# A change to a kernel

A Trainium2 kernel in raw Bass. Each change is traced through the code before it is run; then its result is given, and at the end why.

## The inputs

From the reference program:

~~~python
D_MODEL = 1024
BATCH = 1
SEQ = 256
DEPTH = 4
N_MIXERS = 3
PLE_DIM = 256
D_FF = 2816
EPS = 1e-6
HG_HEADS = 8
HG_DK = D_MODEL // HG_HEADS
HG_DV = D_MODEL // HG_HEADS
HG_CHUNK = 64
ML_HEADS = 4
ML_DQK = D_MODEL // 2 // ML_HEADS
ML_DV = D_MODEL // ML_HEADS
ML_CHUNK = 64
ML_GATE_CAP = 15.0
SW_HEADS = 16
SW_KV_HEADS = 4
SW_GROUP = SW_HEADS // SW_KV_HEADS
SW_HD = 64
WINDOW = 128
SW_BLOCK = 128
N_A = (DEPTH + 2) // 3
N_B = (DEPTH + 1) // 3
N_C = DEPTH // 3
DEPTH_2 = 1
HEAD_DIM = 64
BRANCH_WIDTH = D_MODEL // 2
A_GROUPS = ((128, 1), (512, 4), (2048, 16))
A_HEADS = BRANCH_WIDTH // HEAD_DIM
B_HEADS = BRANCH_WIDTH // HEAD_DIM
B_KV_HEADS = B_HEADS // 4
M_HEADS = 4
M_HEAD_DIM = BRANCH_WIDTH // M_HEADS
N_MEM = 256
GRID_W = 64
ROPE_THETA = 10000.0
Q_BLOCK = 128
NORM_EPS = 1e-6
NEG_INF = -1e30
N_BRANCHES = 3
A_QKV = 3 * len(A_GROUPS) * A_HEADS * HEAD_DIM
B_Q = B_HEADS * HEAD_DIM
B_KV = B_KV_HEADS * HEAD_DIM
M_Q = M_HEADS * M_HEAD_DIM
def setup_inputs(seed=0):
    out = dict(first_inputs(seed))
    for name, value in second_inputs(seed + 1).items():
        if name != "x":
            out[name + "_2"] = value
    return out
def setup_inputs(seed=0):
    import zlib
    import numpy as np
    out = dict(_drawn_inputs(seed))
    spreads = {}
    factors = {'hg_g_norm': 3.362,
     'ml_norm': 6.156,
     'sw_q_norm': 8.0,
     'sw_k_norm': 8.0,
     'sw_sinks': 117.573,
     'b_merge_2': 3.172,
     'q_norm_2': 3.883,
     'k_norm_2': 14.668,
     'g_mem_2': 9.524,
     'w_br_a_2': 3.67,
     'g_post_2': 5.481}
    for name, (base, spread) in spreads.items():
        noise = np.random.default_rng([zlib.crc32(name.encode()), seed]).standard_normal(out[name].shape)
        drawn = base * np.exp(spread * noise) if base else spread * noise
        out[name] = __import__('jax').numpy.asarray(drawn.astype(out[name].dtype))
    for name, factor in factors.items():
        out[name] = (out[name] * factor).astype(out[name].dtype)
    return out
~~~

## The kernel

This version passes the check below. Parts that the changes do not touch are left out, as marked.

~~~python
from contextlib import ExitStack
import numpy as np
import concourse.bass as bass
from concourse import mybir
F32 = mybir.dt.float32
F32R = mybir.dt.float32r
U8 = mybir.dt.uint8
ALU = mybir.AluOpType
ACT = mybir.ActivationFunctionType
AX_X = mybir.AxisListType.X
P = 128
T = 256
TB = T // P
D_MODEL = 1024
KC = D_MODEL // P
# ... lines 16 to 35 left out
UNIT = 2048
RAW = 4
SPLIT = 3
ROUND = 4
BANKS = 4
# ... lines 41 to 52 left out
    for kind, _ in phases:
# ... lines 54 to 126 left out
    for half in range(2):
# ... lines 128 to 181 left out
def constants():
    p = np.arange(P)
    ident = np.eye(P, dtype=np.float32)
    ones = np.ones((P, P), np.float32)
    halves = (p[:, None] // HD == p[None, :] // HD).astype(np.float32)
    causal = (p[:, None] <= p[None, :]).astype(np.float32)
    rot = np.zeros((P, P), np.float32)
# ... lines 189 to 244 left out
def build(nc, phases, x_t, p_t, mem_t, weights, smalls_d, c_common, c_levels, c_swa, c_second, out):
    begin = starts(phases)
    NU = begin[-1]["units"]
    with ExitStack() as ctx:
# ... lines 249 to 264 left out
        S = sb("scratch", [P, 18176])
        ps = ctx.enter_context(nc.psum_tensor("ps", [P, 8, 512], F32))
        eps = sb("eps", [P, 1])
        EPSB = eps[:, 0:1]
        ident, ones, halves, causal, rot, rot32 = (common[:, i * P:(i + 1) * P] for i in range(6))
# ... lines 270 to 273 left out
        def chunks(at, n, t=T):
# ... lines 275 to 283 left out
        x_updated = sem("x_updated")
        xg_ready = sem("xg_ready")
        squares_ready = sem("squares_ready")
        square_sum = sem("square_sum")
        sums_ready = sem("sums_ready")
        rstd_ready = sem("rstd_ready")
# ... lines 290 to 295 left out
        p_loaded = sem("p_loaded")
# ... lines 297 to 303 left out
        act_chain = sem("act_chain")
# ... lines 305 to 309 left out
        def at(i, what):
            return begin[i].get(what, 0)
# ... lines 312 to 316 left out
        def bank(e, ring=BANKS):
            return ps[:, e % ring, :]
        def norm_bank(i):
            return bank(at(i, "banks") + 3) if phases[i][0] == "ple" else ps[:, 7, :]
# ... lines 321 to 328 left out
        SQ = chunks(0, KC)
        SQ_SUM = S[:, UNIT:UNIT + T]
# ... lines 331 to 359 left out
        SW_BIAS = S[:, 7 * UNIT:7 * UNIT + 256]
        SE_QM, SE_KM = chunks(0, 4), chunks(1024, 4)
        SE_VM = S[:, 2048:3072].rearrange("p (b f) -> p b f", b=TB)
        SE_QB, SE_KB = chunks(3072, 4), chunks(4096, 2)
        SE_VB = S[:, 4608:4864].rearrange("p (b f) -> p b f", b=TB)
# ... lines 365 to 371 stand in the diff
        SE_Z = chunks(13568, 2)
        SE_P, SE_PT = S[:, 14080:15104], S[:, 15104:16128]
        SE_GATE = SE_X
        SE_MERGED, SE_Y, SE_YSQ = chunks(0, KC), chunks(2048, KC), chunks(5 * UNIT, KC)
        SE_YR = S[:, 4 * UNIT:4 * UNIT + T]
        SE_CONST = S[:, 16128:18176]
# ... lines 378 to 413 left out
        def dilated_groups(half):
            out = []
            QA, KA, VA = SE_A[half]
            for hp in range(2):
                for n in range(TB):
                    g = dict(slots=2, width=512, k0=0, scale=HD ** -0.5, scores=[], values=[], masked=True, hp=hp, n=n)
                    own_block = slice(n * P, (n + 1) * P)
                    for a, col, keys in ((0, 0, slice(0, T)), (1, 256, own_block), (2, 384, own_block)):
                        for h in range(2):
                            r, c = head_half(h), 2 * a + hp
                            g["scores"].append((512 * h + col, keys.stop - keys.start, QA[r, c, own_block], KA[r, c, keys]))
                    for h in range(2):
                        d = (2 * hp + h) * HD
                        vs = [(VA[:, b, a * 256 + d:a * 256 + d + HD], 4 * h + block_)
                              for a, b, block_ in ((0, 0, 0), (0, 1, 1), (1, n, 2), (2, n, 3))]
                        g["values"].append((head_half(h), 0, vs))
                    out.append(g)
            return out
# ... lines 432 to 437 left out
        def new_sems(tag, names):
            return {n: sem(f"{tag}_{n}") for n in names.split()}
        ATT = "scores bias exp probs turned pt out taken"
        own = []
        for i, (kind, _) in enumerate(phases):
# ... lines 443 to 449 stand in the diff
        def att_before(i, stage=0):
            g = 2 * SW_KV * sum(k == "sw" for k, _ in phases[:i])
            return g + sum((2, 4, 4, 4)[:stage])
# ... lines 453 to 457 left out
        def _(sp):
# ... lines 459 to 476 left out
        def _(pool):
# ... lines 478 to 480 left out
            pool.wait_ge(x_updated, KC)
            pool.dma_start(LEVELS_IN, c_levels).then_inc(consts_loaded, 16)
            pool.dma_start(SE_CONST, c_second).then_inc(second_consts, 16)
            for i, (kind, layer) in enumerate(phases):
                if kind == "ple":
                    pool.wait_ge(x_updated, KC * i)
                    pool.dma_start(PLE_P, p_t[layer]).then_inc(p_loaded, 16)
# ... lines 488 to 495 left out
        def _(pe):
# ... lines 497 to 501 left out
            def project(n, e, a, operand_ready=None, by=1, dn=0, de=0, ring=BANKS, besides={}):
                pe.wait_ge(weights_split, n + 1 + dn)
                pe.wait_ge(bank_read, e + 1 + BANKS - ring + de)
                for k in range(KC):
                    if k in besides:
                        besides[k]()
                    if operand_ready:
                        pe.wait_ge(operand_ready[0], operand_ready[1] + k // by + 1)
                    for half in range(2):
                        wc = slice(k * 256 + half * P, k * 256 + (half + 1) * P)
                        for j, (l, r) in enumerate(passes(n % SPLIT, a, k, wc, slice(0, T), True)):
                            last = nc.tensor.matmul(bank(e, ring)[:, half * T:(half + 1) * T], l, r,
                                                    start=(k == 0 and j == 0 and half == 0),
                                                    stop=(k == KC - 1 and j == 2), skip_group_check=True)
                last.then_inc(weights_used, 1)
# ... lines 517 to 542 left out
            def norm_sums(i):
                if i == 0:
                    pe.wait_ge(consts_loaded, 16)
# ... lines 546 to 551 stand in the diff
                    return
                nc.tensor.matmul(norm_bank(i)[:, 0:T], ones, SQ_SUM, start=True, stop=True).then_inc(sums_ready, 1)
            def token_columns(i):
                pe.wait_ge(rstd_ready, i + 1)
                for b in range(TB):
                    last = nc.tensor.matmul(norm_bank(i)[:, 256 + b:257 + b], rstd[0:1, b * P:(b + 1) * P],
                                            ones[0:1, 0:1], start=True, stop=True)
                last.then_inc(rcol_sums, 1)
            def ffn(i):
                n0, e0, h0 = at(i, "units"), at(i, "banks"), at(i, "hidden")
                x0 = KC * i
# ... lines 563 to 567 left out
                pe.wait_ge(rstd_ready, i + 1)
# ... lines 569 to 579 left out
                project(n0 + 3 * s - 1, e0 + 2 * s, XG)
                project(n0 + 3 * s, e0 + 2 * s + 1, XG)
                down(s - 1, n0 + 3 * s + 1)
                down(s, n0 + 3 * s + 2)
            def ple(i):
# ... lines 585 to 594 stand in the diff
                project(n0, e0, XG, (xg_ready, KC * i))
                project(n0 + 1, e0 + 1, XG)
                norm_sums(i)
                project(n0 + 2, e0 + 2, XG)
                token_columns(i)
                project(n0 + 3, e0 + 3, XG)
# ... lines 601 to 740 left out
            def group_steps(g0, groups):
                def scores(g):
                    if g >= len(groups):
                        return
                    pe.wait_ge(att["exp"], g0 + g)
                    if "ready" in groups[g]:
                        pe.wait_ge(*groups[g]["ready"])
                    for col, n, q, k in groups[g]["scores"]:
                        last = nc.tensor.matmul(ps[:, 3 + col // 512, col % 512:col % 512 + n], q, k, start=True, stop=True)
                    last.then_inc(att["scores"], 1)
# ... lines 751 to 773 left out
            def attention(g0, groups, bufs, read="exp", late=False):
                PR, PT = bufs
                def scores(g):
                    if g >= len(groups):
                        return
                    if g >= 2:
                        pe.wait_ge(att[read], g0 + g - 1)
                    if "ready" in groups[g]:
                        pe.wait_ge(*groups[g]["ready"])
                    for at_, n, q, k in groups[g]["scores"]:
                        at_ += 1024 * (g % 2)
                        last = nc.tensor.matmul(ps[:, at_ // 512, at_ % 512:at_ % 512 + n], q, k, start=True, stop=True)
                    last.then_inc(att["scores"], 1)
# ... lines 787 to 817 left out
            def sw(i):
                m = own[i]
                n0, e0 = at(i, "units"), at(i, "banks")
                def sums(p):
                    pe.wait_ge(m["sq"], p + 1)
                    nc.tensor.matmul(ps[:, 4 + p % 4, :], halves,
                                     SW_SQ[:, 2 * (p % 4):2 * (p % 4) + 2].rearrange("p c t -> p (c t)"),
                                     start=True, stop=True).then_inc(m["sums"], 1)
# ... lines 826 to 831 left out
                pe.wait_ge(m["rs"], 4)
# ... lines 833 to 838 left out
                attention(att_before(i), groups, ATT_SW, read="bias")
                w_out(i, n0 + 7, e0 + 7)
            def banks_clear(g):
                for what in ("bias", "exp", "pt", "taken"):
                    pe.wait_ge(att[what], g)
            def second(i):
# ... lines 845 to 854 stand in the diff
                                            start=True, stop=True)
                last.then_inc(m["memcols"], 1)
                project_tokens(n0 + 2, e0 + 2, MO)
                token_columns(i)
                project_tokens(n0 + 3, e0 + 3, MO)
                project(n0 + 4, e0 + 4, XG, (xg_ready, KC * i))
                for u in range(5, 8):
                    project(n0 + u, e0 + u, XG)
                for p in range(3):
                    pe.wait_ge(m["sq"], p + 1)
                    nc.tensor.matmul(ps[:, 5 + p, :], halves,
                                     SE_SQ[:, 2 * p:2 * p + 2].rearrange("p c t -> p (c t)"),
                                     start=True, stop=True).then_inc(m["sums"], 1)
                project(n0 + 8, e0 + 8, XG)
                project_tokens(n0 + 9, e0 + 9, XG)
                for p in range(3):
                    pe.wait_ge(m["x"], p + 1)
                    pair = (SE_QB[:, 2 * p:2 * p + 2] if p < 2 else SE_KB).rearrange("p c t -> p (c t)")
                    nc.tensor.matmul(ps[:, 5 + p, :], rot32, pair, start=True, stop=True).then_inc(m["rot"], 1)
# ... lines 874 to 877 left out
                for half in range(2):
                    u0 = 10 + 9 * half
                    groups = dilated_groups(0) if half else first
                    scores, turn, values = group_steps(att_before(i, 2 * half), groups)
                    def rotate(p):
                        r = 3 + 6 * half + p
                        pe.wait_ge(bank_read, e0 + u0 + p + 5)
                        if r > 3:
# ... lines 886 to 908 stand in the diff
                    turn(u)
                    scores(u + 1)
                banks_clear(att_before(i, 4))
                pe.wait_ge(bank_read, e0 + 34 + 4)
                n, e = n0 + 34, e0 + 34
                for br in range(3):
                    pe.wait_ge(m["mlo"], br + 1)
# ... lines 916 to 920 left out
                def square_sums(u):
                    if u == 0:
                        pe.wait_ge(m["merged"], 9)
                    pe.wait_ge(m["fsq"], u + 1)
# ... lines 925 to 931 left out
                square_sums(3).then_inc(m["fin"], 1)
            for i, (kind, _) in enumerate(phases):
                XG, MO = operands(i)
                {"ffn": ffn, "ple": ple, "hg": hg, "ml": ml, "sw": sw, "second": second}[kind](i)
        @block.scalar
        def _(act):
            def high(m, dm=0, turn=0):
                if m >= NU:
                    return
                act.wait_ge(raw_full[m % RAW], 16 * turn + 16 * (m // RAW + 1))
                if m >= SPLIT:
# ... lines 943 to 949 stand in the diff
                    besides()
                act.wait_ge(sums_ready, i + 1)
                sums = norm_bank(i)[:, 0:T]
                nc.scalar.activation(rstd[:], sums, ACT.Ln, bias=EPSB, scale=1.0 / D_MODEL).then_inc(act_chain, 1)
                chain[0] += 1
                act.wait_ge(act_chain, chain[0])
                nc.scalar.activation(rstd[:], rstd[:], ACT.Exp, scale=-0.5).then_inc(rstd_ready, 1)
            chain = [0]
            def link(ins):
                chain[0] += 1
                ins.then_inc(act_chain, 1)
                act.wait_ge(act_chain, chain[0])
            def ffn(i):
                n0, h0 = at(i, "units"), at(i, "hidden")
                norm(i, n0 + SPLIT)
                def up(j, n, dn=0, dh=0, turn=0, early=False):
                    act.wait_ge(up_scaled, h0 + j + 1 + dh)
                    nc.scalar.activation(FFN_T[:, 2 + j % 2], FFN_T[:, j % 2], ACT.Silu).then_inc(silu_ready, 1)
                    if not early:
                        high(n + SPLIT, dn, turn)
# ... lines 970 to 973 left out
                high(n0 + 4 + SPLIT)
# ... lines 975 to 980 stand in the diff
                        up(2 * s, n0 + 3 * s - 1, 3 * ROUND * it, 2 * ROUND * it, turn)
                        up(2 * s + 1, n0 + 3 * s, 3 * ROUND * it, 2 * ROUND * it, turn)
                        high(n0 + 3 * s + 1 + SPLIT, 3 * ROUND * it, turn)
# ... lines 984 to 986 left out
                high(n0 + 3 * s + 1 + SPLIT)
# ... lines 988 to 994 stand in the diff
                    act.wait_ge(bank_read, e0 + u + 5)
                    pair = PLE_T[:, 2 * u:2 * u + 2]
# ... lines 997 to 1005 stand in the diff
                        high(unit + u + SPLIT)
                    act.wait_ge(bank_read, e + u + 5)
                    pair = value[:, 2 * u:2 * u + 2]
                    nc.scalar.activation(pair, pair, func).then_inc(m["gate"], 1)
# ... lines 1010 to 1015 left out
            def hg(i):
                m = own[i]
                n0, e0 = at(i, "units"), at(i, "banks")
                if phases[i][1] > 0:
                    act.wait_ge(m["lbdiff"], 1)
                    nc.scalar.activation(tiny[:, 16:48], tiny[:, 16:48], ACT.Exp).then_inc(m["lbexp"], 1)
# ... lines 1022 to 1045 left out
                def gate(u):
# ... lines 1047 to 1119 left out
            def group_steps(g0, groups):
                def exps(g):
                    if g >= len(groups):
                        return
                    G = groups[g]
                    t = tiny[:, 32 * (g % 3):32 * (g % 3) + 32]
                    act.wait_ge(att["bias"], g0 + g + 1)
                    act.wait_ge(att["turned"], g0 + g)
                    scores = ps[:, 3:5, :].rearrange("p b t -> p (b t)")
                    for s in range(G["slots"]):
                        part = slice(s * G["width"], (s + 1) * G["width"])
                        p = SE_P[:, part]
                        last = nc.scalar.activation(p, p if "masked" in G else scores[:, part], ACT.Exp, bias=t[:, 4 + s:5 + s],
                                                    scale=G["scale"], accum_out=t[:, 8 + s:9 + s])
                    last.then_inc(att["exp"], 1)
                def copies(g):
                    if g >= len(groups):
                        return
                    act.wait_ge(att["turned"], g0 + g + 1)
                    act.wait_ge(att["out"], g0 + g)
                    nc.scalar.copy(SE_PT, ps[:, 5:7, :].rearrange("p b t -> p (b t)")).then_inc(att["pt"], 1)
                return exps, copies
            def attention(g0, groups, bufs, sinks=False, from_psum=False):
                PR, PT = bufs
                def exps(g):
                    if g == len(groups):
                        return
                    G = groups[g]
                    t = tiny[:, 32 * (g % 3):32 * (g % 3) + 32]
                    act.wait_ge(att["bias"], g0 + g + 1)
                    if from_psum and g >= len(PR):
                        act.wait_ge(att["turned"], g0 + g - len(PR) + 1)
                    if sinks:
                        nc.scalar.activation(t[:, 12:16], t[:, 12:16], ACT.Exp, scale=G["scale"])
                    for s in range(G["slots"]):
                        p = PR[g % len(PR)][:, s * G["width"] + G["k0"]:(s + 1) * G["width"]]
                        src = ps[:, 2 * (g % 2) + s // 2, (s % 2) * 256:(s % 2 + 1) * 256] if from_psum else p
                        last = nc.scalar.activation(p, src, ACT.Exp, bias=t[:, 4 + s:5 + s], scale=G["scale"],
                                                    accum_out=t[:, 8 + s:9 + s])
                    last.then_inc(att["exp"], 1)
# ... lines 1160 to 1171 left out
            def sw(i):
# ... lines 1173 to 1175 left out
                def roots(p0, p1):
                    for p in range(p0, p1):
                        act.wait_ge(m["sums"], p + 1)
# ... lines 1179 to 1182 left out
                    for p in range(p0, p1):
                        r = SW_SQ[:, 2 * (p % 4):2 * (p % 4) + 2]
                        nc.scalar.activation(r, r, ACT.Exp, scale=-0.5).then_inc(m["rs"], 1)
                for u in range(6):
# ... lines 1187 to 1189 left out
                    nc.scalar.activation(SW_SQ[:, 2 * (u % 4):2 * (u % 4) + 2], sw_pair(u),
                                         ACT.Square).then_inc(m["sq"], 1)
# ... lines 1192 to 1197 left out
                attention(att_before(i), quad_groups(SW_QK, SW_QK[:, 8:12], SW_V, SW_KV, True), ATT_SW, sinks=True)
                for u in range(4):
                    act.wait_ge(att["taken"], att_before(i) + 2 * u + 2)
                    nc.scalar.copy(mo_hi[:, 2 * u:2 * u + 2], SW_O[:, 2 * u:2 * u + 2]).then_inc(mo_high, 1)
                for u in range(4):
                    high(n0 + 7 + u + SPLIT)
# ... lines 1204 to 1214 stand in the diff
                    act.wait_ge(bank_read, e0 + 4 + p + 5)
                    pair = SE_QB[:, 2 * p:2 * p + 2] if p < 2 else SE_KB
                    nc.scalar.activation(SE_SQ[:, 2 * p:2 * p + 2], pair, ACT.Square).then_inc(m["sq"], 1)
                    high(n0 + 4 + p + SPLIT)
                high(n0 + 7 + SPLIT)
                for p in range(3):
                    act.wait_ge(m["sums"], p + 1)
                    ins = nc.scalar.activation(SE_SQ[:, 2 * p:2 * p + 2].rearrange("p c t -> p (c t)"), ps[:, 5 + p, :],
                                               ACT.Ln, bias=EPSB, scale=1.0 / HD)
                link(ins)
                for p in range(3):
                    r = SE_SQ[:, 2 * p:2 * p + 2]
                    nc.scalar.activation(r, r, ACT.Exp, scale=-0.5).then_inc(m["rs"], 1)
                high(n0 + 8 + SPLIT)
# ... lines 1229 to 1241 stand in the diff
                    s, c = 4 * (br % 2), 4 * BRANCHES[br]
                    act.wait_ge(m["gated"], 2 * br + 2)
                    nc.scalar.copy(mo_hi[:, s:s + 4], SE_O[:, c:c + 4]).then_inc(m["mhi"], 1)
                for u in range(6):
                    high(n0 + 28 + u + SPLIT)
                    act.wait_ge(bank_read, e0 + 28 + u + 5)
                    t = SE_GATE[u % 2]
                    nc.scalar.activation(t, t, ACT.Silu).then_inc(m["gate"], 1)
# ... lines 1250 to 1254 left out
                for br in range(3):
# ... lines 1256 to 1259 left out
                    for u in range(4):
# ... lines 1261 to 1265 left out
                        ins.then_inc(m["merge"], 1)
# ... lines 1267 to 1269 left out
                        if br == 2:
                            act.wait_ge(m["merged"], 8 + u + 1)
                            nc.scalar.copy(mo_hi[:, 2 * u:2 * u + 2],
                                           SE_MERGED[:, 2 * u:2 * u + 2]).then_inc(m["high"], 1)
# ... lines 1274 to 1276 left out
                for u in range(4):
                    act.wait_ge(bank_read, e + u + 5)
                    nc.scalar.activation(SE_YSQ[:, 2 * u:2 * u + 2], SE_Y[:, 2 * u:2 * u + 2],
                                         ACT.Square).then_inc(m["fsq"], 1)
# ... lines 1281 to 1291 left out
        def _(dve):
            chain = [0]
            def link(ins):
                chain[0] += 1
                ins.then_inc(dve_chain, 1)
                dve.wait_ge(dve_chain, chain[0])
            V = nc.vector
            def low(m, dm=0):
                if m >= NU:
                    return
                dve.wait_ge(weights_hi, m + 1 + dm)
                V.tensor_tensor(w_lo[:, m % SPLIT, :], raw[:, m % RAW, :], w_hi[:, m % SPLIT, :].bitcast(F32),
                                ALU.subtract).then_inc(weights_split, 1)
# ... lines 1305 to 1308 left out
            def sum_chunks(v, out):
                link(V.tensor_tensor(v[:, 0:4], v[:, 0:4], v[:, 4:8], ALU.add))
                link(V.tensor_tensor(v[:, 0:2], v[:, 0:2], v[:, 2:4], ALU.add))
                return V.tensor_tensor(out, v[:, 0], v[:, 1], ALU.add)
            def norm(i, early, besides=None):
                dve.wait_ge(squares_ready, i + 1)
                sum_chunks(SQ, SQ_SUM).then_inc(square_sum, 1)
                low(early)
                if besides:
                    besides()
                dve.wait_ge(rstd_ready, i + 1)
# ... lines 1320 to 1332 left out
            def next_operand(i, c0, n):
                if i + 1 == nphase:
                    return
                g = next_gain(i + 1)
                xg_hi, xg_lo = operands(i + 1)[0]
                for two in range(c0, c0 + n, 2):
                    for c in (two, two + 1):
                        V.tensor_scalar(xg_hi[:, c], x[:, c], gain(g, c), None, ALU.mult).then_inc(x_updated, 1)
                    for c in (two, two + 1):
                        dve.wait_ge(x_updated, KC * (i + 1) + c + 1)
                        V.scalar_tensor_tensor(xg_lo[:, c], x[:, c], gain(g, c), xg_hi[:, c].bitcast(F32), ALU.mult,
                                               ALU.subtract).then_inc(xg_ready, 1)
# ... lines 1345 to 1356 left out
            def ffn(i):
# ... lines 1358 to 1377 left out
                    dve.wait_ge(consts_loaded, 32)
                    link(V.tensor_copy(levels[:], LEVELS_IN))
# ... lines 1380 to 1385 stand in the diff
                        up(2 * s + 1, n0 + 3 * s, 3 * ROUND * it, 2 * ROUND * it)
                        low(n0 + 3 * s + 1 + SPLIT, 3 * ROUND * it)
# ... lines 1388 to 1391 left out
                for u in range(4):
                    if u < 3:
                        dve.wait_ge(acc_ready, at(i, "acc") + u + 1)
                    else:
                        dve.wait_ge(weights_used, n0 + HCH + STEPS)
                    two = x[:, 2 * u:2 * u + 2]
# ... lines 1398 to 1400 left out
            second_lows = []
            def ple(i):
                n0, e0 = at(i, "units"), at(i, "banks")
                to_second = phases[i + 1:i + 2] == [("second", 0)]
                norm(i, n0 + SPLIT, (lambda: memory_operand(i, 0, 4)) if to_second else None)
                def gated(u):
# ... lines 1407 to 1413 stand in the diff
                        next_operand(i, 2 * (u - 1), 2)
                    if 0 < u < 3 and to_second:
                        memory_operand(i, 2 + 2 * u, 2)
# ... lines 1417 to 1430 stand in the diff
                    dve.wait_ge(p_loaded, 16 * (at(i, "ple") + 2))
                    dve.wait_ge(weights_used, at(i, "units") + 1)
                for c in range(c0, c0 + n):
                    V.tensor_scalar(mo_hi[:, c], SE_MEM[:, c], gain(S_GMEM, c), None, ALU.mult).then_inc(ready["memhi"], 1)
                for c in range(c0, c0 + n):
                    dve.wait_ge(ready["memhi"], c + 1)
                    V.scalar_tensor_tensor(mo_lo[:, c], SE_MEM[:, c], gain(S_GMEM, c), mo_hi[:, c].bitcast(F32),
                                           ALU.mult, ALU.subtract).then_inc(ready["memready"], 1)
            def tail(i, m, unit, e, gate, value):
# ... lines 1440 to 1443 left out
                for u in range(4):
# ... lines 1445 to 1450 left out
                    dve.wait_ge(m["gate"], u + 1)
# ... lines 1452 to 1455 left out
            def residual(i, unit, e):
                for u in range(4):
                    dve.wait_ge(weights_used, unit + u + 1)
                    two = x[:, 2 * u:2 * u + 2]
                    V.tensor_tensor(two, two, pair(e + u), ALU.add).then_inc(bank_read, 1)
# ... lines 1461 to 1489 left out
            def hg(i):
# ... lines 1491 to 1494 left out
                for u in range(4):
                    if u == 2:
                        columns(i)
                    two = slice(2 * u, 2 * u + 2)
# ... lines 1499 to 1539 left out
                def normalise(p):
                    two = slice(2 * p, 2 * p + 2)
# ... lines 1542 to 1545 left out
                def multiply_gate(p):
                    two = slice(2 * p, 2 * p + 2)
# ... lines 1548 to 1555 left out
                def gate(u):
# ... lines 1557 to 1614 left out
            def ml(i):
# ... lines 1616 to 1669 left out
                for p in range(2):
                    two = slice(2 * p, 2 * p + 2)
# ... lines 1672 to 1681 left out
            def group_steps(g0, groups, place):
                def stats(g):
                    return tiny[:, 32 * (g % 3):32 * (g % 3) + 32]
                def logits(g):
                    if g >= len(groups):
                        return
                    G, t = groups[g], stats(g)
                    n = G["slots"]
                    src = ps[:, 3:5, :].rearrange("p b t -> p (b t)").rearrange("p (s k) -> p s k", s=n)
                    dve.wait_ge(att["scores"], g0 + g + 1)
                    if "masked" in G:
                        dve.wait_ge(att["turned"], g0 + g)
                        masked = SE_P.rearrange("p (s k) -> p s k", s=n)
                        mask = SE_MASK[:, G["n"], :].unsqueeze(1).broadcast_to([P, n, 512])
                        link(V.tensor_tensor(masked, src, mask, ALU.add))
                        src = masked
                    link(V.tensor_reduce(t[:, 0:n], src, AX_X, ALU.max))
                    V.tensor_scalar(t[:, 4:4 + n], t[:, 0:n], -G["scale"], None, ALU.mult).then_inc(att["bias"], 1)
                def probs(g):
                    if g >= len(groups):
                        return
                    G, t = groups[g], stats(g)
                    n, w = G["slots"], G["width"]
                    dve.wait_ge(att["exp"], g0 + g + 1)
                    link(V.reciprocal(t[:, 16:16 + n], t[:, 8:8 + n]))
                    for s in range(n):
                        p = SE_P[:, s * w:(s + 1) * w]
                        ins = V.tensor_scalar(p, p, t[:, 16 + s:17 + s], None, ALU.mult)
                    ins.then_inc(att["probs"], 1)
# ... lines 1711 to 1717 left out
            def attention(g0, groups, bufs, out, bias=None, sinks=False, besides={}):
                PR = bufs[0]
                def logits(g):
# ... lines 1721 to 1738 left out
                        link(V.scalar_tensor_tensor(mx, sink, 1.0 / G["scale"], mx, ALU.mult, ALU.max))
                        V.scalar_tensor_tensor(sx, sink, 1.0 / G["scale"], mx, ALU.mult, ALU.subtract)
                    V.tensor_scalar(t[:, 4:4 + n], t[:, 0:n], -G["scale"], None, ALU.mult).then_inc(att["bias"], 1)
                def probs(g):
                    G = groups[g]
                    t = tiny[:, 32 * (g % 3):32 * (g % 3) + 32]
                    n, w, k0 = G["slots"], G["width"], G["k0"]
                    dve.wait_ge(att["exp"], g0 + g + 1)
                    if sinks:
                        link(V.tensor_tensor(t[:, 8:8 + n], t[:, 8:8 + n], t[:, 12:12 + n], ALU.add))
                    link(V.reciprocal(t[:, 16:16 + n], t[:, 8:8 + n]))
                    for s in range(n):
                        p = PR[g % len(PR)][:, s * w + k0:(s + 1) * w]
                        ins = V.tensor_scalar(p, p, t[:, 16 + s:17 + s], None, ALU.mult)
                    ins.then_inc(att["probs"], 1)
# ... lines 1754 to 1773 left out
            def sw(i):
# ... lines 1775 to 1783 left out
                def roots(p):
                    dve.wait_ge(m["rs"], p + 1)
# ... lines 1786 to 1801 left out
                attention(att_before(i), quad_groups(SW_QK, SW_QK[:, 8:12], SW_V, SW_KV, True), ATT_SW,
                          lambda G: (SW_O[:, 2 * G["kv"]:2 * G["kv"] + 2, G["n"] * P:(G["n"] + 1) * P], slice(0, P), 2),
                          bias=alibi, sinks=True, besides={-1: lambda: (roots(4), roots(5))})
# ... lines 1805 to 1807 left out
                                    mo_hi[:, 2 * u:2 * u + 2].bitcast(F32), ALU.subtract).then_inc(mo_ready, 1)
                residual(i, n0 + 7, e0 + 7)
# ... lines 1810 to 1816 stand in the diff
                    V.tensor_tensor(SE_KM[:, 2 * u:2 * u + 2], pair(e0 + u), row(SE_RMEM, 2), ALU.mult).then_inc(bank_read, 1)
                    if u:
                        low(n0 + u + SPLIT)
                dve.wait_ge(m["memcols"], 1)
# ... lines 1821 to 1826 stand in the diff
                B = [SE_QB[:, 0:2], SE_QB[:, 2:4], SE_KB]
                for p in range(3):
# ... lines 1829 to 1832 left out
                for p in range(3):
                    dve.wait_ge(m["rs"], p + 1)
# ... lines 1835 to 1843 left out
                def rope(r, src, dst):
                    V.tensor_tensor(dst, src, row(COS, 2), ALU.mult)
                    dve.wait_ge(m["rot"], r + 1)
                    link(V.tensor_tensor(SE_Z, pair(2, True), row(SIN, 2), ALU.mult))
                    V.tensor_tensor(dst, dst, SE_Z, ALU.add).then_inc(m["roped"], 1)
                Z = [SE_O[:, 2 * p:2 * p + 2] for p in range(3)]
                def rope_sines():
                    for p in range(3):
                        dve.wait_ge(m["rot"], p + 1)
                        V.tensor_tensor(Z[p], pair(5 + p, True), row(SIN2, 2), ALU.mult)
                def rope_rest(p):
# ... lines 1855 to 1857 left out
                    V.tensor_tensor(B[p], B[p], Z[p], ALU.add).then_inc(m["roped"], 1)
# ... lines 1859 to 1864 left out
                for half in range(2):
                    u0 = 10 + 9 * half
                    QA, KA, VA = SE_A[half]
                    if half:
# ... lines 1869 to 1878 stand in the diff
                            scale(n, e, SE_X[u % 2], ring=2)
                        else:
# ... lines 1881 to 1885 left out
                        logits(u + 1)
                        if u == 0 and not half:
# ... lines 1888 to 1895 stand in the diff
                    c = 4 * BRANCHES[br]
# ... lines 1897 to 1904 stand in the diff
                    scale(n0 + 28 + u, e0 + 28 + u, t, ring=2)
                    take(u - 1)
                    low(n0 + 28 + u + SPLIT)
                    logits(u + 1)
                    dve.wait_ge(m["gate"], u + 1)
                    V.tensor_tensor(SE_O[:, c:c + 2], SE_O[:, c:c + 2], t, ALU.mult).then_inc(m["gated"], 1)
# ... lines 1911 to 1914 left out
                for br in range(3):
# ... lines 1916 to 1919 left out
                    for u in range(4):
                        t, two = SE_GATE[u % 2], SE_MERGED[:, 2 * u:2 * u + 2]
                        scale(n + 2 + u, e + u, t)
                        dve.wait_ge(m["merge"], 4 * br + u + 1)
                        if br == 0:
                            V.tensor_tensor(two, t, pair(4 + u, True), ALU.mult).then_inc(m["merged"], 1)
                        else:
                            link(V.tensor_tensor(t, t, pair(4 + u, True), ALU.mult))
                            V.tensor_tensor(two, two, t, ALU.add).then_inc(m["merged"], 1)
# ... lines 1929 to 1931 left out
                        if br == 2:
                            dve.wait_ge(m["high"], u + 1)
# ... lines 1934 to 1942 left out
                dve.wait_ge(m["frs"], 1)
# ... lines 1944 to 1979 left out
~~~

## The check

Each version is built for the chip and then run in the instruction-level simulator with its race detector on. The run must end, and the outputs must be finite and agree with the reference within bounds. A version can fail by a data race, a semaphore race, a deadlock, NaN or inf, wrong values, a read of memory that it has not written, or a refusal by the build. The simulator fills memory that was never written with NaN and refuses most reads of bytes that still belong to an earlier tile.

## Change 1, to the kernel above

~~~diff
--- before.py
+++ after.py
@@ -365,7 +365,7 @@
         SE_A = [(chunks(a, 6), chunks(a + 1536, 6), S[:, a + 3072:a + 4608].rearrange("p (b f) -> p b f", b=TB))
                 for a in (7936, 0)]
         SE_O = chunks(4864, 12)
-        SE_MSUM, SE_RMEM = S[:, 4864:5120], S[:, 5120:5376]
+        SE_MSUM, SE_RMEM = S[:, 13568:13824], S[:, 13824:14080]
         SE_MEM, SE_MSQ = chunks(4 * UNIT, KC), chunks(5 * UNIT, KC)
         SE_SQ = chunks(4 * UNIT, 6)
         SE_X = [chunks(12544 + i * 512, 2) for i in range(2)]
@@ -443,7 +443,7 @@
             names = {"hg": "lbdiff lbexp sig forget qsilu qk diag level masked copied o sq sums logs rs gate prod",
                      "ml": "wif gates lin soft row cols ucol bcast arg exp scores w num den guard gexp nrm h sq sums rs done gate prod",
                      "sw": "sq sums rs qk",
-                     "second": "memhi memready memsq memsum memsums memrs memcols sq sums rs x rot roped gate gated mhi mlo merge merged high low fsq fin frs"
+                     "second": "xfinal memhi memready memsq memsum memsums memrs memcols sq sums rs x rot roped gate gated mhi mlo merge merged high low fsq fin frs"
                      }.get(kind, "")
             own.append(new_sems(f"{kind}{i}", names) if names else {})
         att = new_sems("att", ATT)
@@ -546,6 +546,10 @@
                 if phases[i][0] == "ple":
                     pe.wait_ge(bank_read, at(i, "banks") + 4)
                 pe.wait_ge(square_sum, i + 1)
+                if phases[i + 1:i + 2] == [("second", 0)]:
+                    pe.wait_ge(own[i + 1]["memsum"], 1)
+                    nc.tensor.matmul(norm_bank(i)[:, T:2 * T], ones, SE_MSUM, start=True,
+                                     stop=True).then_inc(own[i + 1]["memsums"], 1)
                 if phases[i][0] == "second":
                     nc.tensor.matmul(in_order(norm_bank(i)[:, 0:T]), ones, token_order(SQ_SUM),
                                      start=True, stop=True).then_inc(sums_ready, 1)
@@ -585,10 +589,12 @@
                 n0, e0, x0 = at(i, "units"), at(i, "banks"), KC * i
                 pe.wait_ge(p_ready, at(i, "ple") + 1)
                 rows(n0, MO, 4, True, True, cleared=(x_updated, x0 + 1, 2))
-                project(n0 + 1, e0, XG, (xg_ready, x0), besides={4: lambda: norm_sums(i)})
+                project(n0 + 1, e0, XG, (xg_ready, x0), besides={6: lambda: norm_sums(i)})
                 project(n0 + 2, e0 + 1, XG)
                 project(n0 + 3, e0 + 2, XG)
                 pe.wait_ge(rstd_ready, i + 1)
+                if phases[i + 1:i + 2] == [("second", 0)]:
+                    pe.wait_ge(own[i + 1]["memrs"], 1)
                 project(n0 + 4, e0 + 3, XG)
             def mixer_head(i):
                 n0, e0 = at(i, "units"), at(i, "banks")
@@ -845,10 +851,7 @@
                 m = own[i]
                 n0, e0 = at(i, "units"), at(i, "banks")
                 project(n0, e0, MO, (m["memready"], 0))
-                pe.wait_ge(m["memsum"], 1)
-                nc.tensor.matmul(ps[:, 4, 0:T], ones, SE_MSUM, start=True, stop=True).then_inc(m["memsums"], 1)
-                project(n0 + 1, e0 + 1, MO)
-                norm_sums(i)
+                project(n0 + 1, e0 + 1, MO, besides={4: lambda: norm_sums(i)})
                 pe.wait_ge(m["memrs"], 1)
                 for b in range(TB):
                     last = nc.tensor.matmul(ps[:, 4, T + b:T + b + 1], SE_RMEM[0:1, b * P:(b + 1) * P], ones[0:1, 0:1],
@@ -886,23 +889,24 @@
                             pe.wait_ge(m["roped"], r)
                         nc.tensor.matmul(ps[:, 2, :], rot, SE_X[p % 2].rearrange("p c t -> p (c t)"),
                                          start=True, stop=True).then_inc(m["rot"], 1)
-                    if half:
-                        pe.wait_ge(m["roped"], 9)
-                    scores(0)
+                    if not half:
+                        scores(0)
+                    first_scores = group_steps(att_before(i, 2 + half), dilated_groups(half))[0]
                     for u in range(9):
                         n, e = n0 + u0 + u, e0 + u0 + u
                         if u < 6:
                             project(n, e, XG, ring=2)
                         else:
                             project_tokens(n, e, XG, ring=2)
+                        if u == 7:
+                            pe.wait_ge(m["roped"], 9 + 6 * half)
+                            first_scores(0)
                         if 0 < u < 7:
                             rotate(u - 1)
                         values(u - 1)
                         turn(u)
                         scores(u + 1)
                 scores, turn, values = group_steps(att_before(i, 3), dilated_groups(1))
-                pe.wait_ge(m["roped"], 15)
-                scores(0)
                 for u in range(6):
                     project(n0 + 28 + u, e0 + 28 + u, XG, ring=2)
                     values(u - 1)
@@ -943,7 +947,10 @@
                     act.wait_ge(weights_used, m + 1 - SPLIT + dm)
                 nc.scalar.copy(w_hi[:, m % SPLIT, :], raw[:, m % RAW, :]).then_inc(weights_hi, 1)
             def norm(i, early, besides=None):
-                act.wait_ge(x_updated, KC * (i + 1))
+                if phases[i][0] == "second":
+                    act.wait_ge(own[i]["xfinal"], 1)
+                else:
+                    act.wait_ge(x_updated, KC * (i + 1))
                 nc.scalar.activation(SQ, x[:], ACT.Square).then_inc(squares_ready, 1)
                 high(early)
                 if besides:
@@ -975,6 +982,9 @@
                 if i + 1 < nphase and phases[i + 1][0] == "ple":
                     act.wait_ge(p_loaded, 16 * (at(i, "ple") + 1))
                     nc.scalar.copy(mo_hi[:, 4:6], PLE_P).then_inc(p_hi_ready, 1)
+                if phases[i + 2:i + 3] == [("second", 0)]:
+                    act.wait_ge(p_loaded, 16 * (at(i, "ple") + 2))
+                    nc.scalar.activation(SE_MSQ, SE_MEM, ACT.Square).then_inc(own[i + 2]["memsq"], 1)
                 with act.Fori(0, (STEPS - 3) // ROUND) as it:
                     for s in range(2, 2 + ROUND):
                         turn = 3 * ROUND // RAW * it
@@ -988,7 +998,14 @@
                 high(n0 + 3 * s + 2 + SPLIT)
             def ple(i):
                 n0, e0 = at(i, "units"), at(i, "banks")
-                norm(i, n0 + SPLIT)
+                def memory_log():
+                    act.wait_ge(own[i + 1]["memsums"], 1)
+                    act.wait_ge(sums_ready, i + 1)
+                    link(nc.scalar.activation(SE_RMEM, norm_bank(i)[:, T:2 * T], ACT.Ln, bias=EPSB, scale=1.0 / D_MODEL))
+                to_second = phases[i + 1:i + 2] == [("second", 0)]
+                norm(i, n0 + SPLIT, memory_log if to_second else None)
+                if to_second:
+                    nc.scalar.activation(SE_RMEM, SE_RMEM, ACT.Exp, scale=-0.5).then_inc(own[i + 1]["memrs"], 1)
                 for u in range(4):
                     if u < 3:
                         high(n0 + 1 + u + SPLIT)
@@ -997,9 +1014,6 @@
                     nc.scalar.activation(pair, pair, ACT.Sigmoid).then_inc(ple_gate, 1)
                     if u == 3:
                         high(n0 + 1 + u + SPLIT)
-                    if u == 1 and phases[i + 1:i + 2] == [("second", 0)]:
-                        act.wait_ge(p_loaded, 16 * (at(i, "ple") + 2))
-                        nc.scalar.activation(SE_MSQ, SE_MEM, ACT.Square).then_inc(own[i + 1]["memsq"], 1)
             def gates_out(i, m, unit, e, value, func):
                 for u in range(4):
                     if u < 3:
@@ -1204,11 +1218,7 @@
             def second(i):
                 m = own[i]
                 n0, e0 = at(i, "units"), at(i, "banks")
-                def memory_root():
-                    act.wait_ge(m["memsums"], 1)
-                    link(nc.scalar.activation(SE_RMEM, ps[:, 4, 0:T], ACT.Ln, bias=EPSB, scale=1.0 / D_MODEL))
-                    nc.scalar.activation(SE_RMEM, SE_RMEM, ACT.Exp, scale=-0.5).then_inc(m["memrs"], 1)
-                norm(i, n0 + SPLIT, memory_root)
+                norm(i, n0 + SPLIT)
                 for u in range(1, 4):
                     high(n0 + u + SPLIT)
                 for p in range(3):
@@ -1229,13 +1239,15 @@
                 high(n0 + 9 + SPLIT)
                 for half in range(2):
                     exps, copies = group_steps(att_before(i, 2 * half), dilated_groups(0) if half else memory_and_b())
-                    exps(0)
+                    if not half:
+                        exps(0)
                     for u in range(9):
                         high(n0 + 10 + 9 * half + u + SPLIT)
                         copies(u)
                         exps(u + 1)
+                        if u == 7:
+                            group_steps(att_before(i, 2 + half), dilated_groups(half))[0](0)
                 exps, copies = group_steps(att_before(i, 3), dilated_groups(1))
-                exps(0)
                 def fill(br):
                     if br == 2:
                         act.wait_ge(weights_used, n0 + 36)
@@ -1380,6 +1392,9 @@
                 if i + 1 < nphase and phases[i + 1][0] == "ple":
                     dve.wait_ge(p_hi_ready, at(i, "ple") + 1)
                     V.tensor_tensor(mo_lo[:, 4:6], PLE_P, mo_hi[:, 4:6].bitcast(F32), ALU.subtract).then_inc(p_ready, 1)
+                if phases[i + 2:i + 3] == [("second", 0)]:
+                    dve.wait_ge(own[i + 2]["memsq"], 1)
+                    sum_chunks(SE_MSQ, SE_MSUM).then_inc(own[i + 2]["memsum"], 1)
                 with dve.Fori(0, (STEPS - 3) // ROUND) as it:
                     for s in range(2, 2 + ROUND):
                         up(2 * s, n0 + 3 * s - 1, 3 * ROUND * it, 2 * ROUND * it)
@@ -1407,7 +1422,12 @@
                     dve.wait_ge(ple_gate, 4 * at(i, "ple") + u + 1)
                     two = PLE_T[:, 2 * u:2 * u + 2]
                     link(V.tensor_tensor(two, two, pair(4 + u, True), ALU.mult))
-                    link(V.tensor_tensor(x[:, 2 * u:2 * u + 2], x[:, 2 * u:2 * u + 2], two, ALU.add))
+                    added = V.tensor_tensor(x[:, 2 * u:2 * u + 2], x[:, 2 * u:2 * u + 2], two, ALU.add)
+                    if u == 3 and to_second:
+                        added.then_inc(own[i + 1]["xfinal"], 1)
+                        dve.wait_ge(own[i + 1]["xfinal"], 1)
+                    else:
+                        link(added)
                 for u in range(4):
                     scale(n0 + 1 + u, e0 + u, PLE_T[:, 2 * u:2 * u + 2])
                     if u and not to_second:
@@ -1417,14 +1437,11 @@
                     if u < 3:
                         low(n0 + 1 + u + SPLIT)
                     gated(u)
-                    if u == 2 and to_second:
-                        dve.wait_ge(own[i + 1]["memsq"], 1)
-                        sum_chunks(SE_MSQ, SE_MSUM).then_inc(own[i + 1]["memsum"], 1)
-                if not to_second:
-                    next_operand(i, 6, 2)
                 if to_second:
                     second_lows.append(operand_parts(i))
-                low(n0 + 4 + SPLIT)
+                else:
+                    next_operand(i, 6, 2)
+                    low(n0 + 4 + SPLIT)
             def memory_operand(i, c0, n):
                 ready = own[i + 1]
                 if c0 == 0:
@@ -1810,7 +1827,11 @@
             def second(i):
                 m = own[i]
                 n0, e0 = at(i, "units"), at(i, "banks")
-                norm(i, n0 + SPLIT, second_lows[0])
+                dve.wait_ge(squares_ready, i + 1)
+                sum_chunks(SQ, SQ_SUM).then_inc(square_sum, 1)
+                low(n0 + 2)
+                low(n0 + SPLIT)
+                second_lows[0]()
                 dve.wait_ge(m["memrs"], 1)
                 for u in range(2):
                     dve.wait_ge(weights_used, n0 + u + 1)
@@ -1821,6 +1842,7 @@
                 link(V.tensor_copy(rcol[:, 2:4], ps[:, 4, T:T + 2]))
                 for u in range(2, 4):
                     if u == 3:
+                        dve.wait_ge(rstd_ready, i + 1)
                         columns(i)
                     scale_tokens(n0 + u, e0 + u, SE_VM[:, :, 256 * (u - 2):256 * (u - 1)], 2)
                     low(n0 + u + SPLIT)
@@ -1869,10 +1891,11 @@
                         logits, probs, take = group_steps(att_before(i, 2), dilated_groups(0), place_a(0))
                     else:
                         logits, probs, take = group_steps(att_before(i, 0), memory_and_b(), place)
-                    logits(0)
+                    next_logits, next_probs, _ = group_steps(att_before(i, 2 + half), dilated_groups(half), None)
                     if not half:
+                        logits(0)
                         rope_sines()
-                    probs(0)
+                        probs(0)
                     for u in range(9):
                         n, e = n0 + u0 + u, e0 + u0 + u
                         if u < 6:
@@ -1888,8 +1911,12 @@
                             rope_rest(0)
                             rope_rest(1)
                             rope_rest(2)
+                        if u == 7:
+                            next_logits(0)
                         low(n + SPLIT)
                         probs(u + 1)
+                        if u == 7:
+                            next_probs(0)
                 def fill(br):
                     s = 4 * (br % 2)
                     dve.wait_ge(m["mhi"], br + 1)
@@ -1897,8 +1924,6 @@
                     V.tensor_tensor(mo_lo[:, s:s + 4], SE_O[:, c:c + 4], mo_hi[:, s:s + 4].bitcast(F32),
                                     ALU.subtract).then_inc(m["mlo"], 1)
                 logits, probs, take = group_steps(att_before(i, 3), dilated_groups(1), place_a(1))
-                logits(0)
-                probs(0)
                 for u in range(6):
                     t = SE_GATE[u % 2]
                     c = 4 * BRANCHES[u // 2] + 2 * (u % 2)
~~~

### Trace

1. The hunks in order.
- SE_MSUM and SE_RMEM move to S 13568:13824 and 13824:14080.
- `xfinal` is a new semaphore.
- `norm_sums` gains a memory-sum matmul into `norm_bank(i)[:, T:2*T]`, with `memsums`.
- PE ple runs `norm_sums` at k=6 and waits `memrs` before its last project.
- PE second drops its memory sum in bank 4 and runs `norm_sums` at k=4 of unit n0+1.
- The PE, ACT and DVE halves start the next stage's group 0 at u == 7.
- ACT `norm` waits `xfinal` for second. The square of SE_MEM moves into the ffn two phases earlier, and Ln/Exp of SE_RMEM moves into ple.
- DVE memory sum moves into that ffn. In ple, the last x addition increments `xfinal` and `low(n0 + 4 + SPLIT)` goes. DVE second opens with its own norm sequence and gets a later `rstd_ready` wait.

2. Scratch move. SE_X is 12544 to 13568, SE_Z starts at 13568 with 512 columns (to 14080), and SE_P starts at 14080. The new names therefore share bytes only with SE_Z among the printed second-phase buffers. SE_Z is first written in `rope`. DVE's last RMEM read is the `row(SE_RMEM, 2)` loop, earlier on DVE. PE's RMEM read precedes `memcols`, which DVE waits for. That alias is ordered, DVE's own read by the linked copy into `rcol[:, 2:4]` that follows it. SE_MSQ is 10240 to 12288. The ffn's own scratch map is left out, so an overlap with 8192:14080 cannot be tested.

3. Is memory loaded in the ffn? ACT waits `p_loaded, 16 * (at(i, "ple") + 2)`. For the ffn before the ple the ple count is the same, so the value equals the one `memory_operand` waits for. The P load needs `x_updated, KC * i` with i the ple, which is met at the ffn's start. The condition on the SE_MEM load is in left-out pool lines. If it asks only for P consumption, ACT has already issued the `p_hi_ready` copy and DVE `p_ready`, so no cycle appears.

4. Memory sum. ACT squares and increments `memsq`; DVE waits for it, reduces with linked adds, and increments `memsum`. PE in ple waits `memsum` 1 before reading SE_MSUM. The target is bank(e0+3), whose former reader is covered by `bank_read, at + 4` (release of e0-1). Both matmuls have start=True and neither accumulates, so clearing bits costs nothing. The open group of unit n0+1 sits in bank e0 % 4, another bank.

5. Could ACT read that bank while PE writes the norm sum? `memory_log` waits both `memsums` and `sums_ready`, so both matmuls are complete. Could PE's project into e0+3 collide with the Ln? It waits `rstd_ready` and `memrs`, both after the reads. The Exp in place follows `link` on the Ln.

6. Ple progress. ACT's `high(n0+3)` needs weights_used n0+1, given by `rows(n0)`. DVE has issued the ffn sum already and gives `square_sum` without PE. PE at k=6 then gets everything; no cycle.

7. `xfinal`. Additions u=0..2 are linked; u=3 increments `xfinal`, so x is complete when ACT squares it. DVE's PLE_T reads and ple rstd reads come before it, and bank 7 is last read in gated(3). Replacing one link keeps `chain[0]` correct, since `link` alone counts. DVE's own `wait_ge(xfinal, 1)` keeps the x read safe for the operand writes. The square may now run beside the XG writes, and both only read x.

8. Units. With second's n0 = ple n0+5, the removed `low(n0+4+3)` is second n0+2, now `low(n0 + 2)`, followed by `low(n0+3)`. ACT issues high(n0+2) at ple u=3, and high(n0+3) after its square, needing weights_used n0+1. PE's unit n0 needs `memready`, whose eight chunks come before `xfinal`. Its besides at k=4 of n0+1 needs `square_sum`, which DVE gives before either low. No deadlock.

9. Does a later `rstd_ready` wait on DVE expose SQ or SQ_SUM? SE_KM (1024:2048) lies over SQ, but its halves were consumed by a linked add. SE_VM starts at 2048, over SQ_SUM, which PE reads in `norm_sums`. The first write there follows unit n0+2. Its `scale_tokens` body is not shown, but DVE first waits `memcols`, issued on PE after `norm_sums`; matmuls start and complete in program order, as the Trainium skill's tensor engine page states. SQ_SUM is safe by that wait. `columns(i)` and later scales come after `rstd_ready`.

10. Bank 4 columns. PE writes T+b after `memrs`. The last bank-4 reader was gated(0), linked before the later memready increments that unit n0 required. Covered.

11. Early group, half 0. Stages begin at 0, 2, 6, 10, relative to g. At u=7 PE finishes project 7, waits `roped` 9, then `exp` 6 and writes banks 3 and 4. The ropes need rotate(5), issued at u=6. DVE `next_logits(0)` waits scores 7 and turned 6 (turn(5) at u=5). ACT does high for u=7, then exps(0) on bias 7. DVE's low for u=7 has its high before that, then `next_probs(0)` waits exp 7. The chain is acyclic. PE's project 8 uses a unit split at u=5.

12. Half 1 likewise waits `roped` 15 and exp 10. Old groups (4) are finished. Stats slot 0 was used by group 3, whose exp DVE has already waited for in probs(3). The removed `scores(0)`, `logits(0)`, `probs(0)` and `exps(0)` each have exactly one replacement, so counts match.

13. Suspicion: group 0 used to imply V complete, but now its logits precede DVE's u=8 write of VA columns 512:768. PE's values(0) runs at u=1 of the next half, after project(e0+20, ring=2). That project waits bank_read e+3 = e0+23, the release of e0+18, which is half 0's u=8. For the tail, project e0+29 waits e0+32, the release of e0+27, half 1's u=8. That wait closes it, given that the token scaling releases its bank after writing V.

14. SE_A[1] (0:4608) overwrites QM, KM, VM in half 1 from results of half-1 projects, which follow every old group's PE reads. The early group reads SE_A[0] Q and K, already roped. In the tail SE_GATE reuses SE_X; rotate(5) is done by `roped` 15.

15. Weighing. No printed line shows a fault. The riskiest new access is values(0) reading V after the early start, closed by the ring=2 `bank_read` wait. What remains is the unseen ffn scratch map and the pool condition for SE_MEM, which could give a race or a hang. The forecast is a pass.

Verdict before the run: it passes the check (chance of passing: 77 in 100).

### Result

The version passed the check. It also gave the right result on a Trainium2 chip.

## Why change 1 passed

A near version failed with a data race:

~~~text
PsumBankConflict: PSUM bank conflict (core 0): Activation READ(ps) and the earlier PE WRITE(ps) both use PSUM bank 2, partitions 0-31, and nothing orders them: the earlier instruction is PE instruction #17253 and engine Activation is only synchronized with PE instructions through #17252.
Prior Instruction I-14102 :  PE Matmult out=[dt.float32@ps_set+1024:[[4096, 128], [1, 256]]] in=[dt.float32@scratch_set+2048:[[18176, 128], [1, 256]], dt.float32@common_set+128:[[1280, 128], [1, 128]]] start_tensor_calc=True stop_tensor_calc=True tile_size=(128, 128) tile_position=(0, 0)  update:S[sums_ready]++1
[cut]
~~~

From that version to this one:

~~~diff
--- before.py
+++ after.py
@@ -1001,4 +1001,5 @@
                 def memory_log():
                     act.wait_ge(own[i + 1]["memsums"], 1)
+                    act.wait_ge(sums_ready, i + 1)
                     link(nc.scalar.activation(SE_RMEM, norm_bank(i)[:, T:2 * T], ACT.Ln, bias=EPSB, scale=1.0 / D_MODEL))
                 to_second = phases[i + 1:i + 2] == [("second", 0)]
~~~

It most easily breaks at the shared norm bank in `ple`. `norm_sums` issues two matmuls in a row into `norm_bank(i)`: the memory sum into `[:, T:2 * T]`, incrementing `memsums`, then the norm sum into `[:, 0:T]`, incrementing `sums_ready`. `memory_log` on ACT reads the first one's columns.

The near version waited only for `memsums`. Its message names a PE write at `ps_set+1024`, 256 columns, from `scratch_set+2048` (`SQ_SUM`), updating `sums_ready`. 1024 / 512 gives bank 2, columns 0 to 255. ACT was synchronized only through #17252, which is likely the memory-sum matmul, so nothing ordered its read of the bank after #17253's write. The ACT instruction is not named in full, but the single differing line, `act.wait_ge(sums_ready, i + 1)`, ties it to the `Ln` of `memory_log`.

The deciding rule is in the message and in the Trainium skill's PSUM page: two engines may not use one bank and quadrant at once, even at disjoint columns. With the added wait both matmuls are complete before `Ln` reads. The later `project(n0 + 4, e0 + 3, XG)` into that bank follows `rstd_ready` and `memrs`. The passing version also gave the right result on the chip; the near version on the chip is not run.

The trace in hindsight. The forecast was right, and step 5 decided it: it asked whether ACT could read the bank while PE wrote the norm sum, and closed that with the waits on `memsums` and `sums_ready`, of which the near version lacked the second. Recounted, bank wait `at + 4` releases e0-1, groups start at 0, 2, 6, 10, and `e0 + 23` and `e0 + 32` release e0+18 and e0+27. Steps 2 and 3 left open the ffn's scratch map and the pool condition for `SE_MEM`, and step 13 leaned on the unprinted body of `scale_tokens`. The passing run settles these for the checker; the chip run showed only a right result.

To carry over. When a change puts a second matmul result into a PSUM bank that another engine reads, check that the reader waits for every matmul into that bank and quadrant that does not itself wait for the read, not only the one whose columns it reads.
